# Splitting the first load of x into two column ranges and reordering the start-up work on ScalarE and VectorE around the first turned groups

A Trainium2 kernel in raw Bass, reviewed for correctness before it was run.

## The reference

~~~python
import math
import jax, jax.numpy as jnp
from jax import lax
import numpy as np
D_MODEL = 2048
BATCH = 1
SEQ = 256
DEPTH = 2
F32 = jnp.float32
ALPHA = (2.0 * DEPTH) ** 0.25
BETA = (8.0 * DEPTH) ** -0.25
RWKV_HEAD_DIM = 64
RWKV_DIM = D_MODEL // 2
RWKV_HEADS = RWKV_DIM // RWKV_HEAD_DIM
DECAY_LORA = 96
ICL_LORA = 96
GATE_LORA = 256
W_DECAY_SCALE = 0.606531
RWKV_GN_EPS = 64e-5
RWKV_SHIFT_COLS = 3 * RWKV_DIM + DECAY_LORA + ICL_LORA + GATE_LORA
GLA_HEADS = 4
GLA_VDIM = D_MODEL // 2
GLA_KDIM = GLA_VDIM // 2
GLA_DK = GLA_KDIM // GLA_HEADS
GLA_DV = GLA_VDIM // GLA_HEADS
GLA_GATE_LORA = 16
GLA_GATE_NORMALIZER = 16.0
GLA_CHUNK = 64
AB_IN = RWKV_SHIFT_COLS + 2 * GLA_KDIM + GLA_VDIM + GLA_GATE_LORA + GLA_VDIM
AB_OUT = RWKV_DIM + GLA_VDIM
DIFF_HEAD_DIM = 64
DIFF_V_DIM = 2 * DIFF_HEAD_DIM
DIFF_HEADS = D_MODEL // DIFF_V_DIM
DIFF_Q_DIM = DIFF_HEADS * 2 * DIFF_HEAD_DIM
DIFF_VDIM_TOT = DIFF_HEADS * DIFF_V_DIM
Q_BLOCK = 128
ROPE_THETA = 10000.0
D_FF = -(-(8 * D_MODEL) // (3 * 256)) * 256
N_EVEN = (DEPTH + 1) // 2
N_ODD = DEPTH // 2
kernel_name = "bidir_hybrid_rwkv7_gla_diffattn_deepnorm_adaln"
def _split(z, sizes):
    idx = np.cumsum(sizes)[:-1].tolist()
    return jnp.split(z, idx, axis=-1)
def _layer_norm(x, g, b, eps=1e-5):
    xf = x.astype(F32)
    mu = jnp.mean(xf, -1, keepdims=True)
    var = jnp.mean(jnp.square(xf - mu), -1, keepdims=True)
    return ((xf - mu) * lax.rsqrt(var + eps)).astype(x.dtype) * g + b
def _rms_norm(x, g, eps=1e-5):
    xf = x.astype(F32)
    return (xf * lax.rsqrt(jnp.mean(xf * xf, -1, keepdims=True) + eps)).astype(x.dtype) * g
def _l2norm(t, eps=1e-12):
    tf = t.astype(F32)
    return (tf / jnp.maximum(jnp.sqrt(jnp.sum(tf * tf, -1, keepdims=True)), eps)).astype(t.dtype)
def _centred_shift(z):
    zp = jnp.pad(z, ((0, 0), (1, 1), (0, 0)))
    return 0.5 * (zp[:, :-2] + zp[:, 2:])
def _ada(c, w, b):
    mod = jax.nn.silu(c) @ w + b
    shift, scale, gate = jnp.split(mod[:, None, :], 3, axis=-1)
    return shift, scale, gate
def _rwkv7_scan(r, w, k, v, kk, a):
    dt = r.dtype
    xs = tuple(t.astype(F32) for t in (r, w, k, v, kk, a))
    def step(S, inp):
        r_t, w_t, k_t, v_t, kk_t, a_t = inp
        sa = -jnp.einsum('dbhvk,dbhk->dbhv', S, kk_t)
        S = (S * w_t[..., None, :] + sa[..., :, None] * (kk_t * a_t)[..., None, :]
             + v_t[..., :, None] * k_t[..., None, :])
        return S, jnp.einsum('dbhvk,dbhk->dbhv', S, r_t)
    S0 = jnp.zeros(r.shape[1:] + (r.shape[-1],), F32)
    _, y = lax.scan(step, S0, xs)
    return y.astype(dt)
def _rwkv7_mixer(z, mu, w0, w_up, a0, a_up, g_up, k_k, k_a, r_k, gn_g, gn_b):
    B, T, _ = z.shape
    H, N = RWKV_HEADS, RWKV_HEAD_DIM
    z = z + (_centred_shift(z) - z) * mu
    r, k, v, wd, ad, gd = _split(z, (RWKV_DIM, RWKV_DIM, RWKV_DIM, DECAY_LORA, ICL_LORA, GATE_LORA))
    w = jnp.exp(-W_DECAY_SCALE * jax.nn.sigmoid(
        w0[:, None, None, :] + jnp.einsum('btr,drc->dbtc', jnp.tanh(wd), w_up)))
    a = jax.nn.sigmoid(a0 + ad @ a_up)
    g = jax.nn.sigmoid(gd) @ g_up
    heads = lambda t: t.reshape(t.shape[:-1] + (H, N))
    kk = _l2norm(heads(k * k_k))
    k = k * (1.0 + (a - 1.0) * k_a)
    r_h, k_h, v_h, a_h, w_h = heads(r), heads(k), heads(v), heads(a), heads(w)
    tm = lambda t: jnp.moveaxis(t, 1, 0)
    def both(t):
        t = tm(t)
        return jnp.stack([t, t[::-1]], axis=1)
    w_t = jnp.stack([tm(w_h[0]), tm(w_h[1])[::-1]], axis=1)
    y = _rwkv7_scan(both(r_h), w_t, both(k_h), both(v_h), both(kk), both(a_h))
    y = jnp.moveaxis(y[:, 0] + y[::-1, 1], 0, 1)
    y = _layer_norm(y, gn_g.reshape(H, N), gn_b.reshape(H, N), eps=RWKV_GN_EPS)
    y = y + jnp.sum(r_h * k_h * r_k, -1, keepdims=True) * v_h
    return y.reshape(B, T, RWKV_DIM) * g
def _gla_chunked(q, k, v, log_g):
    dt = v.dtype
    q, k, v, log_g = (t.astype(F32) for t in (q, k, v, log_g))
    T = q.shape[-2]
    n = T // GLA_CHUNK
    chunk = lambda t: t.reshape(t.shape[:-2] + (n, GLA_CHUNK, t.shape[-1]))
    q, k, v, log_g = chunk(q), chunk(k), chunk(v), chunk(log_g)
    b = lax.cumsum(log_g, axis=log_g.ndim - 2)
    b_last = b[..., -1:, :]
    qb = q * jnp.exp(b)
    kb = k * jnp.exp(-b)
    mask = jnp.tril(jnp.ones((GLA_CHUNK, GLA_CHUNK), bool))
    att = jnp.where(mask, jnp.einsum('...nid,...njd->...nij', qb, kb), 0.0)
    o = jnp.einsum('...nij,...njv->...niv', att, v)
    kv = jnp.einsum('...ncd,...ncv->...ndv', k * jnp.exp(b_last - b), v)
    decay = jnp.exp(b_last[..., 0, :])
    def step(S, inp):
        dec, kv_n = inp
        return S * dec[..., :, None] + kv_n, S
    S0 = jnp.zeros(kv.shape[:-3] + kv.shape[-2:], F32)
    _, S_prev = lax.scan(step, S0, (jnp.moveaxis(decay, -2, 0), jnp.moveaxis(kv, -3, 0)))
    S_prev = jnp.moveaxis(S_prev, 0, -3)
    o = o + jnp.einsum('...ncd,...ndv->...ncv', qb, S_prev)
    return o.reshape(o.shape[:-3] + (T, o.shape[-1])).astype(dt)
def _gla_mixer(q, k, v, gg, og, gate_up, gate_b, norm_g):
    B, T, _ = q.shape
    H = GLA_HEADS
    log_g = jax.nn.log_sigmoid(jnp.einsum('btr,drc->dbtc', gg, gate_up)
                               + gate_b[:, None, None, :]) / GLA_GATE_NORMALIZER
    def heads(t, dh):
        return jnp.swapaxes(t.reshape(t.shape[:-1] + (H, dh)), -3, -2)
    qh = heads(q, GLA_DK) * (GLA_DK ** -0.5)
    kh, vh, gh = heads(k, GLA_DK), heads(v, GLA_DV), heads(log_g, GLA_DK)
    flip = lambda t: t[..., ::-1, :]
    both = lambda t: jnp.stack([t, flip(t)])
    o = _gla_chunked(both(qh), both(kh), both(vh), jnp.stack([gh[0], flip(gh[1])]))
    o = o[0] + flip(o[1])
    o = _rms_norm(o, norm_g)
    o = jnp.swapaxes(o, 1, 2).reshape(B, T, GLA_VDIM)
    return o * jax.nn.silu(og)
def _mixer_ab(h, w_in, w_out, mu, w0, w_up, a0, a_up, g_up, k_k, k_a, r_k, gn_g, gn_b,
              gate_up, gate_b, norm_g):
    z = h @ w_in
    z_a, q, k, v, gg, og = _split(z, (RWKV_SHIFT_COLS, GLA_KDIM, GLA_KDIM, GLA_VDIM, GLA_GATE_LORA, GLA_VDIM))
    y_a = _rwkv7_mixer(z_a, mu, w0, w_up, a0, a_up, g_up, k_k, k_a, r_k, gn_g, gn_b)
    y_b = _gla_mixer(q, k, v, gg, og, gate_up, gate_b, norm_g)
    return jnp.concatenate([y_a, y_b], -1) @ w_out
def _rope_tables(T, d, dtype):
    inv = ROPE_THETA ** (-jnp.arange(0, d, 2, dtype=F32) / d)
    ang = jnp.arange(T, dtype=F32)[:, None] * inv[None, :]
    return jnp.cos(ang).astype(dtype), jnp.sin(ang).astype(dtype)
def _apply_rope(x, cos, sin):
    cos, sin = cos[:, None, None, :], sin[:, None, None, :]
    x1, x2 = jnp.split(x, 2, axis=-1)
    return jnp.concatenate([x1 * cos - x2 * sin, x2 * cos + x1 * sin], -1)
def _lambda_init(layer):
    return 0.8 - 0.6 * math.exp(-0.3 * layer)
def _mixer_c(h, w_in, w_out, lam_params, subln_g, lambda_init):
    B, T, _ = h.shape
    H, d = DIFF_HEADS, DIFF_HEAD_DIM
    q, k, v = _split(h @ w_in, (DIFF_Q_DIM, DIFF_Q_DIM, DIFF_VDIM_TOT))
    q = q.reshape(B, T, H, 2, d)
    k = k.reshape(B, T, H, 2, d)
    v = v.reshape(B, T, H, DIFF_V_DIM)
    cos, sin = _rope_tables(T, d, q.dtype)
    q, k = _apply_rope(q, cos, sin), _apply_rope(k, cos, sin)
    lp = lam_params.astype(F32)
    lam = jnp.exp(jnp.sum(lp[0] * lp[1])) - jnp.exp(jnp.sum(lp[2] * lp[3])) + lambda_init
    scale = d ** -0.5
    q_blocks = jnp.moveaxis(q.reshape(B, T // Q_BLOCK, Q_BLOCK, H, 2, d), 1, 0)
    def block(q_blk):
        s = jnp.einsum('bqhcd,bkhcd->bhcqk', q_blk, k, preferred_element_type=F32) * scale
        p = jax.nn.softmax(s, axis=-1)
        p = p[:, :, 0] - lam * p[:, :, 1]
        return jnp.einsum('bhqk,bkhv->bqhv', p.astype(v.dtype), v)
    o = lax.map(block, q_blocks)
    o = jnp.moveaxis(o, 0, 1).reshape(B, T, H, DIFF_V_DIM)
    o = _rms_norm(o, subln_g) * (1.0 - lambda_init)
    return o.reshape(B, T, DIFF_VDIM_TOT) @ w_out
def _swiglu(h, w_in, w_out):
    gate, up = jnp.split(h @ w_in, 2, axis=-1)
    return (jax.nn.silu(gate) * up) @ w_out
def setup_inputs(seed: int = 0) -> dict:
    key = jax.random.key(seed)
    ks = iter(jax.random.split(key, 40))
    nrm = lambda shape, s: jax.random.normal(next(ks), shape, F32) * s
    D = D_MODEL
    return {
        "x": nrm((BATCH, SEQ, D), 1.0),
        "c": nrm((BATCH, D), 1.0),
        "ada_w": nrm((DEPTH, 2, D, 3 * D), 0.2 * D ** -0.5),
        "ada_b": nrm((DEPTH, 2, 3 * D), 0.01),
        "ln_g": 1.0 + nrm((DEPTH, 2, D), 0.02),
        "ln_b": nrm((DEPTH, 2, D), 0.02),
        "ffn_w_in": nrm((DEPTH, D, 2 * D_FF), D ** -0.5),
        "ffn_w_out": nrm((DEPTH, D_FF, D), BETA * D_FF ** -0.5),
        "ab_w_in": nrm((N_EVEN, D, AB_IN), D ** -0.5),
        "ab_w_out": nrm((N_EVEN, AB_OUT, D), BETA * AB_OUT ** -0.5),
        "rwkv_mu": jax.random.uniform(next(ks), (N_EVEN, RWKV_SHIFT_COLS), F32),
        "rwkv_w0": jax.random.uniform(next(ks), (N_EVEN, 2, RWKV_DIM), F32, -4.0, 1.0),
        "rwkv_w_up": nrm((N_EVEN, 2, DECAY_LORA, RWKV_DIM), 0.1),
        "rwkv_a0": nrm((N_EVEN, RWKV_DIM), 0.5),
        "rwkv_a_up": nrm((N_EVEN, ICL_LORA, RWKV_DIM), ICL_LORA ** -0.5),
        "rwkv_g_up": nrm((N_EVEN, GATE_LORA, RWKV_DIM), GATE_LORA ** -0.5),
        "rwkv_k_k": 0.85 + nrm((N_EVEN, RWKV_DIM), 0.1),
        "rwkv_k_a": 1.0 + nrm((N_EVEN, RWKV_DIM), 0.1),
        "rwkv_r_k": nrm((N_EVEN, RWKV_HEADS, RWKV_HEAD_DIM), 0.1),
        "rwkv_gn_g": 1.0 + nrm((N_EVEN, RWKV_DIM), 0.02),
        "rwkv_gn_b": nrm((N_EVEN, RWKV_DIM), 0.02),
        "gla_gate_up": nrm((N_EVEN, 2, GLA_GATE_LORA, GLA_KDIM), GLA_GATE_LORA ** -0.5),
        "gla_gate_b": nrm((N_EVEN, 2, GLA_KDIM), 1.0),
        "gla_norm_g": 1.0 + nrm((N_EVEN, GLA_DV), 0.02),
        "diff_w_in": nrm((N_ODD, D, 2 * DIFF_Q_DIM + DIFF_VDIM_TOT), D ** -0.5),
        "diff_w_out": nrm((N_ODD, DIFF_VDIM_TOT, D), BETA * DIFF_VDIM_TOT ** -0.5),
        "diff_lambda": nrm((N_ODD, 4, DIFF_HEAD_DIM), 0.1),
        "diff_subln_g": 1.0 + nrm((N_ODD, DIFF_V_DIM), 0.02),
    }
def reference(x, c, ada_w, ada_b, ln_g, ln_b, ffn_w_in, ffn_w_out, ab_w_in, ab_w_out,
              rwkv_mu, rwkv_w0, rwkv_w_up, rwkv_a0, rwkv_a_up, rwkv_g_up, rwkv_k_k, rwkv_k_a,
              rwkv_r_k, rwkv_gn_g, rwkv_gn_b, gla_gate_up, gla_gate_b, gla_norm_g,
              diff_w_in, diff_w_out, diff_lambda, diff_subln_g):
    for i in range(DEPTH):
        j = i // 2
        shift, scale, gate = _ada(c, ada_w[i, 0], ada_b[i, 0])
        h = x * (1.0 + scale) + shift
        if i % 2 == 0:
            y = _mixer_ab(h, ab_w_in[j], ab_w_out[j], rwkv_mu[j], rwkv_w0[j], rwkv_w_up[j],
                          rwkv_a0[j], rwkv_a_up[j], rwkv_g_up[j], rwkv_k_k[j], rwkv_k_a[j],
                          rwkv_r_k[j], rwkv_gn_g[j], rwkv_gn_b[j],
                          gla_gate_up[j], gla_gate_b[j], gla_norm_g[j])
        else:
            y = _mixer_c(h, diff_w_in[j], diff_w_out[j], diff_lambda[j], diff_subln_g[j],
                         _lambda_init(i))
        x = _layer_norm(ALPHA * x + (1.0 + gate) * y, ln_g[i, 0], ln_b[i, 0])
        shift, scale, gate = _ada(c, ada_w[i, 1], ada_b[i, 1])
        h = x * (1.0 + scale) + shift
        y = _swiglu(h, ffn_w_in[i], ffn_w_out[i])
        x = _layer_norm(ALPHA * x + (1.0 + gate) * y, ln_g[i, 1], ln_b[i, 1])
    return x
_drawn_inputs = setup_inputs
def setup_inputs(seed=0):
    import zlib
    import numpy as np
    out = dict(_drawn_inputs(seed))
    spreads = {}
    factors = {'ada_b': 3.552,
     'rwkv_w_up': 4.433,
     'rwkv_k_k': 7.293,
     'rwkv_k_a': 3.36,
     'rwkv_gn_g': 8.0,
     'rwkv_gn_b': 8.0,
     'gla_gate_up': 3.569,
     'gla_norm_g': 8.0,
     'diff_subln_g': 8.0}
    for name, (base, spread) in spreads.items():
        noise = np.random.default_rng([zlib.crc32(name.encode()), seed]).standard_normal(out[name].shape)
        drawn = base * np.exp(spread * noise) if base else spread * noise
        out[name] = __import__('jax').numpy.asarray(drawn.astype(out[name].dtype))
    for name, factor in factors.items():
        out[name] = (out[name] * factor).astype(out[name].dtype)
    return out
~~~

## The kernel before

This version passed the check below.

Parts that the change does not touch are left out, as marked.

~~~python
from contextlib import ExitStack
import numpy as np
import concourse.bass as bass
from concourse import mybir
ALU = mybir.AluOpType
ACT = mybir.ActivationFunctionType
F32 = mybir.dt.float32
F32R = mybir.dt.float32r
AX_X = mybir.AxisListType.X
P = 128
D = 2048
SEQ = 256
NT = SEQ // P
KT = D // P
W = 512
UK = 4
D_FF = 5632
FG = D_FF // W
HN = 64
RW = D // 2
PAIRS = RW // P
LORA = 96
GATE = 256
Z_WD = 3 * RW
Z_AD = Z_WD + LORA
Z_GD = Z_AD + LORA
Z_Q = Z_GD + GATE
GH = 4
DK = 128
DV = 256
Z_K = Z_Q + GH * DK
Z_V = Z_K + GH * DK
Z_GG = Z_V + GH * DV
GLORA = 16
Z_OG = Z_GG + GLORA
Z = Z_OG + GH * DV
ABC = -(-Z // W)
CH = 64
NCH = SEQ // CH
NU = 2 * NCH
LEVELS = 5
HB = 32
DH = 16
ALPHA = (2.0 * 2) ** 0.25
DECAY = 0.606531
LAMBDA_INIT = 0.8 - 0.6 * float(np.exp(-0.3))
EPS = 1e-5
GN_EPS = 64e-5
T_LN_G, T_LN_B = 0, 64
T_MU, T_W0, T_A0, T_KK, T_KA, T_RK, T_GNG, T_GNB = 128, 156, 172, 180, 188, 196, 204, 212
T_GB, T_NG, T_SUB, T_C = 220, 228, 230, 231
T_ADA = 247
T_N = T_ADA + 192
TABS = (0, 128, 247, 343, 439)
C_ID, C_ONES, C_HEADS, C_SCORE, C_GLA, C_LEVEL, C_RESET, C_COS, C_SIN = (
    0, 128, 256, 384, 640, 896, 896 + 2 * CH + 8 * HB, 896 + 2 * CH + 8 * HB + SEQ, 896 + 2 * CH + 8 * HB + SEQ + 64)
C_I2 = C_SIN + 64
C_FOLD = C_I2 + CH
C_OWN = C_FOLD + P
C_N = C_OWN + CH
# ... lines 61 to 94 left out
def build_trunk(nc, x_in, c_in, ada_w, ada_b, ln_g, ln_b, ffn_w_in, ffn_w_out, ab_w_in, ab_w_out,
# ... lines 96 to 98 left out
    with ExitStack() as ctx:
        def sb(name, shape, dt=F32, stack=ctx):
            return stack.enter_context(nc.sbuf_tensor("s_" + name, shape, dt))
        def sem(name):
            return ctx.enter_context(nc.semaphore(name))
# ... lines 104 to 161 left out
        R_GB = sb("R_GB", [P, 2, NU, P], stack=r2)
        R_AT = sb("R_AT", [P, 2, NU, 2, CH], stack=r2)
        R_VV = sb("R_VV", [P, 2, NCH, CH], stack=r2)
        R_D = sb("R_D", [P, NU, CH], stack=r2)
        R_C0 = sb("R_C0", [P, NU, CH], stack=r2)
        R_W = sb("R_W", [P, NU, HB], stack=r2)
        R_V = sb("R_V", [P, NU, HB], stack=r2)
        R_Q = sb("R_Q", [P, NU, HB], stack=r2)
        R_WF = sb("R_WF", [P, NU, CH], stack=r2)
        R_U = sb("R_U", [P, NU, CH], stack=r2)
        R_S = sb("R_S", [P, NCH - 1, 2, CH], stack=r2)
        R_X = sb("R_X", [P, 2, CH], stack=r2)
# ... lines 174 to 200 left out
        L_S = adawf[:, 1024:2560].rearrange("p (d c n) -> p d c n", d=2, n=DV)
# ... lines 202 to 209 left out
        R_KR = rawf[:, 0:3 * NU * P].rearrange("p (b u n) -> p b u n", b=3, n=P)
        R_GA = rawf[:, 3 * NU * P:6 * NU * P].rearrange("p (b u n) -> p b u n", b=3, n=P)
        R_up = rawf[:, 6 * NU * P:6 * NU * P + 5 * P].rearrange("p (a n) -> p a n", n=P)
        R_lora = rawf[:, 6 * NU * P + 5 * P:6 * NU * P + 5 * P + 4 * SEQ].rearrange("p (j t) -> p j t", t=SEQ)
        R_AB = [xf[:, 8 + 4 * b:12 + 4 * b].rearrange("p k (u s n) -> p (k u) s n", s=2, n=CH) for b in range(2)]
# ... lines 215 to 218 left out
        pa = ctx.enter_context(nc.psum_tensor("pa", [P, 2, W], F32))
        pb = ctx.enter_context(nc.psum_tensor("pb", [P, 2, W], F32))
        py = ctx.enter_context(nc.psum_tensor("py", [P, 2, W], F32))
        pt = ctx.enter_context(nc.psum_tensor("pt", [P, 2, W], F32))
# ... lines 223 to 249 left out
        PA_SKIP = {0: 0, C_DIFF: C_DIFF - (17 + FG)}
        BLOCKS = ((0, 0), (1, 0), (0, 1), (1, 1), (2, 0), (0, 2), (1, 2), (2, 1), (0, 3), (1, 3), (2, 2), (2, 3))
        TURNED = tuple(b for b, (j, g) in enumerate(BLOCKS) if j < 2)
        HEAD_AT = (10, 12, 14, 16, 18, 20, 22, 24, 30, 32, 34, 36, 42, 43, 44, 45)
        PAIR_AT = (19, 24, 31, 36, 43, 44, 47, 48)
        PAIR_SOON = 4
        PART_AT = (7, 9, 11, 13, 15, 17, 19, 21, 23, 25, 27, 28, 29, 30, 31, 33)
        UNITS = 4 * len(BLOCKS)
        OUT_UNITS = ((0, 0), (0, 1), (0, 2), (1, 0), (1, 1), (1, 2), (0, 3), (1, 3),
                     (2, 0), (2, 1), (2, 2), (2, 3), (3, 0), (3, 1), (3, 2), (3, 3))
        OUT_GATE, OUT_LOAD = 53, 53
# ... lines 261 to 266 left out
        JOBS = (0, 4)
        BLOCK_ORDER = (ABC - 1, *range(ABC - 1))
        FIRST_UNITS = 4 * ABC
        QK = KT // 4
        JOB_STEPS = 1 + len(JOBS) * 17
        EARLY = sorted([(ABC * s + 2 + i, s + 1, i) for s in range(3) for i in range(8)]
                       + [(q, 4, i) for i, q in enumerate((13, 14, 24, 26, 27, 37, 39, 40))]
                       + [(q, 5, i) for i, q in enumerate(range(43, 51))])
        EARLY_AT = [q for q, g, i in EARLY]
        EARLY_IN = [sum(32 if g < 4 else 16 for q, g, i in EARLY[slot::2]) for slot in range(2)]
        ROW_LOADS = 32
        ROWS_IN = {-2: 2, -1: 2, 0: 4, 1: 4, 2: 4, 3: 2, 4: 4, 5: 4, 6: 4, 7: 2}
        PART_STEPS = JOB_STEPS + 2 * len(EARLY) - 48
        PART_IN = [n + 16 * (ROW_LOADS // 2) - 16 * 24 for n in EARLY_IN]
        FIRST_JOBS = len(JOBS) + 5 - 3
# ... lines 282 to 463 left out
        def high(act, c, s, width=W):
            act.wait_ge(raw_in[s], c * 16 + (16 * len(JOBS) + 16))
            act.wait_ge(unit_done, c * 4 + s + 1)
            act.activation(wh[:, s % 2, :, 0:width], raw[:, s, :, 0:width], ACT.Copy).then_inc(hi_done, 1)
        def low(dve, c, s, width=W):
            dve.wait_ge(hi_done, c * 4 + s + 1)
            dve.tensor_tensor(wl[:, s % 2, :, 0:width], raw[:, s, :, 0:width],
# ... lines 471 to 581 left out
        def fold_cols(pe, g, n, bank=None):
            bank = pt[:, 1] if bank is None else bank
            pe.wait_ge(fold_ready, n)
            pe.wait_ge(ada_out, g + FIRST_JOBS)
            pe.matmul(bank[:, 0:64], cst[:, C_FOLD:C_FOLD + P], folded[:], start=True, stop=True).then_inc(ada_cols, 1)
        def fold_store(dve, g, bank=None):
            bank = pt[:, 1] if bank is None else bank
            dve.wait_ge(ada_cols, g + (FIRST_JOBS + 1))
            for b in range(4):
# ... lines 591 to 594 left out
        def cond_cols(pe, j, first=False, bank=None):
            pe.wait_ge(ada_step, j * 17 + 18)
            if not first:
                pe.wait_ge(ada_out, j)
            bank = pt[:, 1] if bank is None else bank
            for m in range(4):
                mm = pe.matmul(bank[:, m:m + 1], asum[:, m * P:(m + 1) * P], ones[:, 0:1], start=(m == 0),
                               stop=True, skip_group_check=True)
            mm.then_inc(ada_cols, 1)
        def cond_store(dve, j, bank=None):
            bank = pt[:, 1] if bank is None else bank
            at = JOBS[j] * 4
            dve.wait_ge(ada_cols, j + 1)
            dve.tensor_tensor(ada_flat[:, at:at + 4], bank[:, 0:4], tab[:, T_ADA + at:T_ADA + at + 4],
                              ALU.add).then_inc(ada_out, 1)
        def multiply(pe, c, s, lhs, bank, width=W, start=True, stop=True, tile0=None, k0=None,
                     free=None, groups=None, first=None, mid=None):
            if first is None:
                pe.wait_ge(lo_done, c * 4 + s + 5)
            hi, lo = lhs
            for i in range(NT):
                if free is not None:
                    pe.wait_ge(free[0], free[1] * 2 + 1 + i)
                for k in range(UK):
                    if first is not None and i == 0 and k == 0:
                        pe.wait_ge(lo_first, first)
                    if first is not None and i == 0 and k == 2:
                        pe.wait_ge(lo_done, c * 4 + s + 5)
                    if groups is not None and i == 0 and k % 2 == 0:
                        pe.wait_ge(h_lo, groups + k // 2 + 1)
                    kk = (k0 if k0 is not None else UK * s) + k
                    a_hi, a_lo = hi[:, kk, i * P:(i + 1) * P], lo[:, kk, i * P:(i + 1) * P]
                    w_hi, w_lo = wh[:, s % 2, k, 0:width], wl[:, s % 2, k, 0:width]
# ... lines 628 to 630 left out
                    mm = pe.matmul(o, a_lo, w_hi, start=False, stop=stop and k == UK - 1)
                if i == 0 and tile0 is not None:
                    mm.then_inc(tile0, 1)
                if i == 0 and mid is not None:
                    mid()
            mm.then_inc(unit_done, 1)
        def project(pe, c, n, lhs, done, free, bank, width=W, call=None, between=None, ready=None, mid=None):
            for s in range(4):
                if ready is not None:
                    pe.wait_ge(ready, 2 * s + 2)
                multiply(pe, c, s, lhs, bank, width, start=(s == 0), stop=(s == 3), tile0=done if s == 3 else None,
                         free=(free, n) if s == 0 else None, groups=None if call is None else 8 * call + 2 * s,
                         first=call if s == 0 else None, mid=None if mid is None else lambda s=s: mid(s))
                if between is not None:
                    between(s)
        def turn_bank(call, g):
            return (py, pb, pt)[g % 3] if call else pb if g == 1 else (py, pt)[g % 2]
        def turn_pe(pe, call, groups):
            for g in groups:
# ... lines 650 to 656 left out
                for j in range(2):
                    for i in range(NT):
                        mm = pe.transpose(turn_bank(call, g)[:, j, i * P:(i + 1) * P],
                                          xt[:, i, (2 * g + j) * P:(2 * g + j + 1) * P], ident)
                mm.then_inc(tr_done, 1)
        def turn_project(pe, call, c, n):
            turn_pe(pe, call, range(0, 3))
            project(pe, c, n, (hth, htl), pa_done, pa_free, pa, call=call,
                    mid=lambda s: turn_pe(pe, call, (range(3, 4), range(4, 6), range(6, 8), ())[s]))
        def turn_act(act, call, c, groups=range(0, 8)):
            shift = small[:, 16:32] if call else ada[:, 0, 0:16]
            for g in groups:
# ... lines 669 to 680 left out
                if g == 3 and call:
                    high(act, c, 2)
                if g == 5 and call:
                    high(act, c, 3)
        def factors_dve(dve, sub):
            dve.tensor_scalar(small[:, 0:16], ada[:, sub, 16:32], 1.0, None, ALU.add)
            dve.drain()
            if sub:
                g, b = T_LN_G + 16 * (sub - 1), T_LN_B + 16 * (sub - 1)
                dve.tensor_tensor(small[:, 16:32], small[:, 0:16], tab[:, b:b + 16], ALU.mult)
                dve.drain()
                dve.tensor_tensor(small[:, 16:32], small[:, 16:32], ada[:, sub, 0:16], ALU.add)
                dve.tensor_tensor(small[:, 0:16], small[:, 0:16], tab[:, g:g + 16], ALU.mult)
                dve.drain()
        def first_factors(dve, s):
            dve.drain()
            dve.tensor_scalar(small[:, QK * s:QK * s + QK], ada[:, 0, KT + QK * s:KT + QK * s + QK], 1.0, None, ALU.add)
            dve.drain()
        def turn_dve(dve, call, c, part=None):
            shift = small[:, 16:32] if call else ada[:, 0, 0:16]
            def normal(q):
                if q == 0:
                    dve.wait_ge(end_rstd, call)
                cols = slice(q * W, (q + 1) * W)
                for i in range(NT):
                    ins = dve.tensor_scalar(xt[:, i, cols], xt[:, i, cols], small[:, 88 + 2 * i:89 + 2 * i],
                                            small[:, 38 + i:39 + i], ALU.subtract, ALU.mult)
                ins.then_inc(x_ready, 1)
            def scaled(g):
                k = 2 * g
                dve.wait_ge(tr_done, call * 8 + g + 1)
                if g >= 2:
                    dve.wait_ge(h_lo, call * 8 + g - 1)
                dve.tensor_scalar(htmp[:, g % 2, 0], turn_bank(call, g)[:, 0, 0:SEQ], small[:, k:k + 1], shift[:, k:k + 1],
                                  ALU.mult, ALU.add).then_inc(h_scaled, 1)
            def lower(g):
                dve.wait_ge(h_hi, call * 8 + g + 1)
                dve.tensor_tensor(htl[:, 2 * g:2 * g + 2, :], htmp[:, g % 2],
                                  hth[:, 2 * g:2 * g + 2, :].bitcast(F32), ALU.subtract).then_inc(h_lo, 1)
            def two_groups(g):
                scaled(g)
                scaled(g + 1)
                lower(g)
                lower(g + 1)
            if part is not None:
                two_groups(2 * part)
                return
            normal(0)
            normal(1)
            scaled(0)
            low_first(dve, c, 0)
            lower(0)
            scaled(1)
            low_first(dve, c, 1)
            lower(1)
            for g in (2, 4, 6):
                if g == 4:
                    normal(2)
                    normal(3)
                if g > 2:
                    low(dve, c, g // 2)
                scaled(g)
                lower(g)
                if g == 2:
                    low(dve, c, 1)
                scaled(g + 1)
                lower(g + 1)
# ... lines 748 to 779 left out
        def end_block(dve, n, q):
# ... lines 781 to 789 left out
            for i in range(NT):
                dve.scalar_tensor_tensor(xt[:, i, cols], xt[:, i, cols], ALPHA, ysum[:, i, cols], ALU.mult, ALU.add)
            dve.drain()
            for i in range(NT):
                dve.bn_stats(stats[:, i, q], xt[:, i, cols])
        def end_last(dve, i, bank, free, scale):
            cols = slice(3 * W, 4 * W)
            dve.tensor_tensor(ysum[:, i, cols], bank, gate_bc[:, cols], ALU.mult).then_inc(free, 1)
            dve.drain()
            dve.scalar_tensor_tensor(xt[:, i, cols], xt[:, i, cols], scale, ysum[:, i, cols], ALU.mult, ALU.add)
            dve.drain()
            dve.bn_stats(stats[:, i, 3], xt[:, i, cols])
        def end_dve(dve, n):
            dve.drain()
# ... lines 804 to 811 left out
        def end_norm(pool, n):
            pool.wait_ge(end_var, n + 1)
            pool.tensor_tensor(small[:, 38:40], small[:, 34:36], small[:, 95:96].to_broadcast((P, NT)),
                               ALU.pow).then_inc(end_rstd, 1)
        def end_pool(pool, n, between=None):
            pool.wait_ge(ln_in, n * 32 + 32)
            quarters = [(i, slice(q * W, (q + 1) * W)) for q in range(4) for i in range(NT)]
            for m, (i, cols) in enumerate(quarters):
                if m == 0:
                    pool.wait_ge(h_lo, 8 * n + (12 if between is not None else 16))
                    pool.sem_inc(passed, 1)
                elif between is not None and m in (4, 6):
                    pool.wait_ge(h_lo, 8 * n + 10 + m)
                    pool.sem_inc(passed, 1)
                pool.tensor_tensor(xt[:, i, cols], xt[:, i, cols], lng[:, cols], ALU.mult)
            pool.drain()
            if between is not None:
                for i, cols in quarters[4:8]:
                    pool.tensor_tensor(xt[:, i, cols], xt[:, i, cols], lnb[:, cols], ALU.add)
                pool.drain().then_inc(x_partly, 1)
                between()
                quarters = quarters[0:4]
            for i, cols in quarters:
                pool.tensor_tensor(xt[:, i, cols], xt[:, i, cols], lnb[:, cols], ALU.add)
            pool.drain().then_inc(x_scaled, 1)
        def out_sp(sp, c0, wv, first=0):
# ... lines 838 to 844 left out
                    if q or s >= ahead:
                        high(act, c0 + q, s)
                    if q and s == 0:
                        bank = pa if q > 1 else py
                        act.wait_ge(pa_done, n0 + q)
                        act.activation(ysum[:, 0, (q - 1) * W:q * W], bank[:, 0], ACT.Copy).then_inc(pa_free, 1)
                        act.wait_ge(unit_done, (c0 + q) * 4 + 2)
                        act.activation(ysum[:, 1, (q - 1) * W:q * W], bank[:, 1], ACT.Copy).then_inc(pa_free, 1)
                    g = 4 * q + s - 3
                    if 0 <= g < 4:
                        gate_act(act, n, g, pb[:, g % 2])
        def out_dve(dve, c0, n0, n, ahead=0):
            for q in range(4):
                for s in range(4):
                    if q or s >= ahead:
                        low(dve, c0 + q, s)
                    if q and s == 2:
                        if n == 0:
                            dve.wait_ge(x_in_sem, 32)
                        dve.wait_ge(pa_free, 2 + 2 * (n0 + q))
                        end_block(dve, n, q - 1)
            dve.wait_ge(pa_done, n0 + 4)
            end_last(dve, 0, pa[:, 0], pa_free, ALPHA)
            dve.wait_ge(unit_done, (c0 + 4) * 4 + 2)
            end_last(dve, 1, pa[:, 1], pa_free, ALPHA)
        def out_pe(pe, c0, n0, n, last):
            for q in range(4):
                for s in range(4):
                    if q == 0 and s == 0:
                        continue
                    if q == 0:
                        pe.wait_ge(split_lo, 2 * s + 2)
                    multiply(pe, c0 + q, s, (hth, htl), pa if q else py, start=(s == 0), stop=(s == 3),
                             tile0=pa_done if s == 3 else None, free=(pa_free, n0 + q) if s == 0 and q > 1 else None,
                             mid=last if (q, s) == (0, 1) else None)
                    if (q, s) == (0, 2):
                        pe.wait_ge(head_done, GH)
# ... lines 882 to 961 left out
        def ffn_dve(dve, c0, f, u0, n_end, p0):
# ... lines 963 to 984 left out
            for n in range(4, 8):
                low(dve, c0 + n // 4, n % 4)
            low(dve, c0 + 2, 0)
            product(0, c0, f)
            product(1, c0, f)
            lower(f)
            dve.wait_ge(ysum_zero, 1 if f == 0 else 2)
            def step(g, pair=None, odd=0, last=False):
# ... lines 993 to 996 left out
                for n in range(1, 8):
                    low(dve, c + n // 4, n % 4)
                    if pair is not None:
                        part(n - 1)
                low(dve, c + 2, 0)
                product(0, c, g + f)
                product(1, c, g + f)
                for q in range(1, 4):
                    low(dve, c + 2, q)
                    add(c + 2, q - 1, g * 4 + (u0 - 4 + q - 1))
                    if q < 3 and pair is not None and not odd:
                        part(6 + q)
                    if q == 2 and last:
# ... lines 1010 to 1012 left out
                    if q == 3 and odd and not last:
                        fold_sum(dve)
                low(dve, c + 3, 0)
                add(c + 2, 3, g * 4 + (u0 - 1))
                if last:
# ... lines 1018 to 1033 left out
            for q in range(1, 4):
                low(dve, c0 + 32, q)
                add(c0 + 32, q - 1, u0 + 40 + q - 1)
                end_block(dve, n_end, q - 1)
# ... lines 1038 to 1041 left out
            for i in range(NT):
                dve.scalar_tensor_tensor(xt[:, i, cols], xt[:, i, cols], ALPHA, ysum[:, i, cols], ALU.mult, ALU.add)
            dve.drain()
            dve.wait_ge(py_done, u0 + 44)
# ... lines 1046 to 1048 left out
        def ffn_pe(pe, c0, f, u0, n, p0):
            def turn(g):
# ... lines 1051 to 1056 left out
                mm.then_inc(gu_turned, 1)
            def output(c, u, g, lhs=(guh, gul), between=None):
                pe.wait_ge(gul_ready, g + 1)
                for q in range(4):
                    multiply(pe, c, q, lhs, py, tile0=py_done, k0=0, free=(py_free, u + q))
                    if between is not None:
                        between(q)
            turn_project(pe, n, c0, n_of[f])
            project(pe, c0 + 1, f, (hth, htl), pb_done, pb_free, pb)
            turn(f)
            def step(g, last=None):
# ... lines 1068 to 1070 left out
                project(pe, c + 1, g + f, (hth, htl), pb_done, pb_free, pb)
                output(c + 2, g * 4 + (u0 - 4), g + (f - 1), between=last)
                if last is None:
                    turn(g + f)
            def last(q):
# ... lines 1076 to 1097 left out
        LASTW = Z - (ABC - 1) * W
# ... lines 1099 to 1109 left out
            yield T_W0, rwkv_w0[0].rearrange("a (k p) -> (a k) p", p=P)
            yield T_A0, rwkv_a0[0].rearrange("(k p) -> k p", p=P)
            yield T_KK, rwkv_k_k[0].rearrange("(k p) -> k p", p=P)
            yield T_KA, rwkv_k_a[0].rearrange("(k p) -> k p", p=P)
            yield T_RK, rwkv_r_k[0].rearrange("(k h) n -> k (h n)", h=2)
            yield T_GNG, rwkv_gn_g[0].rearrange("(k p) -> k p", p=P)
            yield T_GNB, rwkv_gn_b[0].rearrange("(k p) -> k p", p=P)
            yield T_GB, gla_gate_b[0].rearrange("a (k p) -> (a k) p", p=P)
            yield T_NG, gla_norm_g[0].rearrange("(k p) -> k p", p=P)
            yield T_SUB, diff_subln_g[0:1, :]
            ab = ada_b.rearrange("a b (k p) -> (a b k) p", p=P)
            yield T_ADA, ab[0:96]
            yield T_ADA + 96, ab[96:192]
        @block.sync
        def _(sp):
            for j, job in enumerate(JOBS):
                for s in range(4):
                    load_first(sp, j, s, cond[0, job, s])
            sp.dma_start(xt[:], x_in[0].rearrange("(i p) d -> p i d", p=P)).then_inc(x_in_sem, 16)
            for q in range(FIRST_UNITS):
                c, s = block_of(q)
                if q < 4:
                    sp.wait_ge(ada_step, len(JOBS) * 17 + (4 * q - 12))
                load_unit(sp, q // 4, q % 4, ab_w[s, :, :, c * W:c * W + width_of(c)], width_of(c), first=q < 4)
                if q == 4:
                    sp.dma_start(cst[:, C_HEADS:C_N], consts[:, C_HEADS:C_N]).then_inc(const_in, 16)
                for n in range(len(EARLY)):
                    if q == (EARLY_AT[n - 2] + 3 if n >= 2 else n + 1):
                        early_load(sp, n)
            for b in range(ROW_LOADS):
                if b == ROW_LOADS - 1:
                    sp.wait_ge(rk_turned, PAIRS)
                    sp.dma_start(L_up[0:GLORA], gla_gate_up[0].rearrange("a r n -> r a n")).then_inc(gla_in, 16)
                row_load(sp, b)
            ab_wo = ab_w_out[0].rearrange("(s i p) n -> s p i n", p=P, i=UK)
            sp.wait_ge(tail_done, PAIRS)
            for s in range(4):
                load_unit(sp, 13, s, ab_wo[s, :, :, 0:W])
            out_sp(sp, 13, ab_wo, first=1)
            ffn_sp(sp, C_FFN0, 0, 48, 5)
            dw = diff_w_in[0].rearrange("(s i p) n -> s p i n", p=P, i=UK)
            for u in range(48):
                j, g = BLOCKS[u // 4]
# ... lines 1153 to 1166 left out
            for half in range(2):
                for i in range(NT):
                    sp.wait_ge(out_ready, 2 * half + i + 1)
                    cols = slice(half * D // 2, (half + 1) * D // 2)
                    sp.dma_start(out_v[:, i, cols], xt[:, i, cols]).then_inc(out_sem, 16)
            sp.wait_ge(out_sem, 64)
        @block.gpsimd
        def _(pool):
# ... lines 1175 to 1228 left out
            def norm(m):
# ... lines 1230 to 1235 left out
                pool.tensor_tensor(s[:, :, 18:20], s[:, :, 22:24], s[:, :, 12:14], ALU.mult).then_inc(at_rstd, 1)
            def turned_block(b, between=None):
                pool.wait_ge(pa_free, 2 + 2 * (17 + FG + b + 1))
                pool.sem_inc(passed, 1)
                rotate(pool, b, 0)
                if between is not None:
                    norm(between)
                rotate(pool, b, 1)
            end_pool(pool, 1, between=lambda: (turned_block(0), turned_block(1)))
            turned_block(2)
            turned_block(3)
            norm(0)
            turned_block(5, between=1)
            turned_block(6)
            norm(2)
            turned_block(8, between=3)
            turned_block(9)
            for m in range(4, DH // 2):
                norm(m)
            end_norm(pool, 2)
            end_pool(pool, 2)
            pool.memset(ysum[:], 0.0).then_inc(ysum_zero, 1)
            end_norm(pool, 3)
        @block.scalar
        def _(act):
            act.dma_start(cst[:, 0:C_HEADS], consts[:, 0:C_HEADS]).then_inc(const_in, 16)
            act.dma_start(rows[0:KT, 4], c_in[0].rearrange("(k p) -> k p", p=P)).then_inc(const_in, 16)
            act.wait_ge(rows_zero, 1)
            for n, (col, src) in enumerate(vectors()):
                if n == 6:
                    act.wait_ge(tab_turned, 1)
                    act.activation(silu_c[:], pa[:, 1, 0:KT], ACT.Silu).then_inc(silu_ready, 1)
                tile = max(i for i in range(4) if TABS[i] <= col)
                r = col - TABS[tile]
                act.dma_start(rows[r:r + src.shape[0], tile, 0:src.shape[1]], src).then_inc(rows_in, 16)
            act.wait_ge(tab_turned, 2)
            act.activation(tab[:], pa[:, 0, 0:T_N], ACT.Copy).then_inc(tab_copied, 1)
            high(act, 0, 0)
            high(act, 0, 1)
            turn_act(act, 0, 0, range(0, 2))
            def rounded(q):
                high(act, q // 4, q % 4, width_of(block_of(q)[0]))
            def first_bank(q):
                return (pa, pb)[q % 2]
            def front_part(q):
                c = block_of(q)[0]
                return z[:, 0, c * W:c * W + width_of(c)], first_bank(q)[:, 0, 0:width_of(c)]
            for q in range(FIRST_UNITS):
                c, s = block_of(q)
                if q % ABC == ABC - 2 and s < 3:
                    turn_act(act, 0, 0, range(2 * s + 2, 2 * s + 4))
                part, bank = front_part(q)
                act.wait_ge(in_done, q + 1)
                act.activation(part, bank, ACT.Copy).then_inc(z0_out, 1)
                if ABC <= q + 2 < FIRST_UNITS:
                    part, bank = front_part(q + 2)
                    act.wait_ge(z0_out, q + 1)
                    act.activation(bank, part, ACT.Copy).then_inc(z0_seeded, 1)
# ... lines 1294 to 1568 left out
            act.wait_ge(split_lo, 8)
            act.dma_start(xt[:], x_in[0].rearrange("(i p) d -> p i d", p=P)).then_inc(x_in_sem, 16)
            out_act(act, 13, 13, 0, ahead=4)
            high(act, C_FFN0, 0)
            high(act, C_FFN0, 1)
            turn_act(act, 1, C_FFN0)
            ffn_act(act, C_FFN0, 0, 17, 1)
            high(act, C_DIFF, 0)
            high(act, C_DIFF, 1)
            turn_act(act, 2, C_DIFF)
            act.wait_ge(x_ready, 8)
            act.dma_start(A_lam[0:1, 0:256], diff_lambda.rearrange("a b n -> a (b n)")).then_inc(lam_in, 16)
# ... lines 1581 to 1668 left out
            high(act, C_FFN1, 0)
            high(act, C_FFN1, 1)
            turn_act(act, 3, C_FFN1)
            ffn_act(act, C_FFN1, FG, n_of[FG], 3)
        @block.vector
        def _(dve):
            dve.sem_inc(lo_done, 4)
            dve.sem_inc(ada_step, 1)
            dve.wait_ge(silu_ready, 1)
            for j in range(len(JOBS)):
                cond_unit(dve, j, 0)
                cond_unit(dve, j, 1)
                if j:
                    dve.wait_ge(tab_copied, 1)
                    cond_store(dve, j - 1)
                cond_unit(dve, j, 2)
                cond_unit(dve, j, 3)
                cond_sum(dve, j, first=j == 0)
            low(dve, 0, 0)
            cond_store(dve, len(JOBS) - 1)
            first_factors(dve, 0)
            turn_dve(dve, 0, 0, part=0)
            def summed(q):
                c = block_of(q)[0]
                cols = slice(c * W, c * W + width_of(c))
                dve.wait_ge(unit_done, q + 3)
                dve.wait_ge(z1_out, min(q - ABC + 1, ABC))
                dve.tensor_tensor(z[:, 1, cols], z[:, 1, cols], (pa, pb)[q % 2][:, 1, 0:width_of(c)],
                                  ALU.add).then_inc(z1_summed, 1)
            for q in range(FIRST_UNITS):
                s, m = divmod(q, ABC)
                if q:
                    low(dve, q // 4, q % 4, width_of(block_of(q)[0]))
                if q - 2 >= ABC:
                    summed(q - 2)
                if s < 3 and m == ABC - 3:
                    quarter_store(dve, s + 1)
                    first_factors(dve, s + 1)
                if s < 3 and m == ABC - 1:
                    turn_dve(dve, 0, 0, part=s + 1)
                if q == 43:
                    half_store(dve, 4)
# ... lines 1711 to 2016 left out
            states(3)
            low(dve, 13, 0)
            gated(2)
            split_low(2)
            split_low(3)
            low(dve, 13, 1)
            split_low(4)
            split_low(5)
            gated(3)
            split_low(6)
            low(dve, 13, 2)
            split_low(7)
            low(dve, 13, 3)
            out_dve(dve, 13, 13, 0, ahead=4)
            end_dve(dve, 0)
            turn_dve(dve, 1, C_FFN0)
            ffn_dve(dve, C_FFN0, 0, 0, 1, 48)
            end_dve(dve, 1)
            turn_dve(dve, 2, C_DIFF)
            def lam_products():
                dve.wait_ge(lam_in, 16)
# ... lines 2038 to 2098 left out
            for w in range(3, UNITS + 16):
# ... lines 2100 to 2112 left out
                if o < 15:
                    low(dve, C_DIFF + (w + 1) // 4 if o < -1 else C_OUT1 + (o + 1) // 4, (w + 1) % 4)
                if w - 3 in PAIR_AT[0:PAIR_SOON]:
                    normed(PAIR_AT.index(w - 3))
# ... lines 2117 to 2144 left out
            end_dve(dve, 2)
            turn_dve(dve, 3, C_FFN1)
            ffn_dve(dve, C_FFN1, FG, 44, 3, 144)
            end_dve(dve, 3)
            dve.wait_ge(ln_in, 4 * 32)
            def centred(i, half):
                x, cols = xt[:, i, half * D // 2:(half + 1) * D // 2], slice(half * D // 2, (half + 1) * D // 2)
                dve.scalar_tensor_tensor(x, x, small[:, 88 + 2 * i:89 + 2 * i], lng[:, cols], ALU.subtract, ALU.mult)
            def finished(i, half):
                x, cols = xt[:, i, half * D // 2:(half + 1) * D // 2], slice(half * D // 2, (half + 1) * D // 2)
                dve.scalar_tensor_tensor(x, x, small[:, 38 + i:39 + i], lnb[:, cols], ALU.mult, ALU.add).then_inc(out_ready, 1)
            centred(0, 0)
# ... lines 2157 to 2167 left out
        def _(pe):
# ... lines 2169 to 2178 left out
            cond_cols(pe, 1)
            pe.wait_ge(x_in_sem, 16)
            turn_pe(pe, 0, range(0, 2))
            def first_unit(q):
# ... lines 2183 to 2193 left out
                        pe.wait_ge(*((z1_out, q - 1) if q - 2 < ABC else (z1_summed, q - 1 - ABC)))
                    for k in range(UK):
                        a_hi, a_lo = hth[:, UK * s + k, i * P:(i + 1) * P], htl[:, UK * s + k, i * P:(i + 1) * P]
                        w_hi, w_lo = wh[:, q % 2, k, 0:width], wl[:, q % 2, k, 0:width]
                        o, seeded = bank[:, i, 0:width], s > 0 and i == 0
                        pe.matmul(o, a_hi, w_hi, start=k == 0 and not seeded, stop=False, skip_group_check=seeded)
                        pe.matmul(o, a_hi, w_lo, start=False, stop=False, skip_group_check=seeded)
                        mm = pe.matmul(o, a_lo, w_hi, start=False, stop=k == UK - 1, skip_group_check=seeded)
                    mm.then_inc(unit_done if i else in_done, 1)
            for q in range(FIRST_UNITS):
                s, m = divmod(q, ABC)
                first_unit(q)
                if q == ABC:
                    pe.wait_ge(const_in, 48)
                if s < 3 and m == ABC - 4:
                    early_cols(pe, s + 1)
                if s < 3 and m == ABC - 3:
                    pe.wait_ge(ada_out, len(JOBS) + s + 1)
                    turn_pe(pe, 0, range(2 * s + 2, 2 * s + 4))
                if q in (41, FIRST_UNITS - 1):
                    early_cols(pe, 4 if q == 41 else 5)
            pe.wait_ge(z0_out, FIRST_UNITS)
            pe.wait_ge(z1_summed, FIRST_UNITS - ABC)
            pe.sem_inc(pa_done, ABC)
            pe.sem_inc(pa_free, 2 * ABC)
            for j, (a, b) in enumerate(((Z_WD, Z_AD), (Z_AD, Z_GD), (Z_GD, Z_GD + P), (Z_GD + P, Z_Q))):
                for i in range(NT):
                    at = (j % 2) * SEQ + i * P
                    mm = pe.transpose(py[0:b - a, j // 2, at:at + P], z[:, i, a:b], ident)
            mm.then_inc(lora_turned, 1)
            row_products(pe, 0)
            row_products(pe, 1)
            pe.wait_ge(lora_ready, 3)
            def two(out_, lhs, rhs, start=False):
                for r in (slice(0, CH), slice(CH, P)):
                    mm = pe.matmul(out_[r], lhs[r], rhs[r], start=start, stop=True, skip_group_check=True)
                return mm
# ... lines 2231 to 2763 left out
INPUTS = ["x", "c", "ada_w", "ada_b", "ln_g", "ln_b", "ffn_w_in", "ffn_w_out", "ab_w_in", "ab_w_out",
# ... lines 2765 to 2767 left out
def kernel(**inputs):
# ... lines 2769 to 2772 left out
    for name in INPUTS:
        a = np.ascontiguousarray(inputs[name])
        arrays[f"in_{name}"] = a
        args.append(nc.dram_tensor(f"in_{name}", a.shape, mybir.dt.from_np(a.dtype), kind="ExternalInput").ap())
    arrays["in_constants"] = constants()
    args.append(nc.dram_tensor("in_constants", (P, C_N), F32, kind="ExternalInput").ap())
    out = nc.dram_tensor("out_0", (1, SEQ, D), F32, kind="ExternalOutput").ap()
# ... lines 2780 to 2783 left out
~~~

## The change

The change shortens the start of the kernel. Only the first 512 columns of `x` are loaded before the first weight units, because the first two turned groups need no more. The other columns follow after the fourth weight unit, and TensorE waits for them just before it turns groups 2 and 3. ScalarE rounds groups 0 and 1 before the second weight unit, and VectorE fits `low(dve, 0, 0)` between scaling these groups and taking their low parts.

~~~diff
--- before.py
+++ after.py
@@ -695,9 +695,9 @@
         def first_factors(dve, s):
             dve.drain()
             dve.tensor_scalar(small[:, QK * s:QK * s + QK], ada[:, 0, KT + QK * s:KT + QK * s + QK], 1.0, None, ALU.add)
             dve.drain()
-        def turn_dve(dve, call, c, part=None):
+        def turn_dve(dve, call, c, part=None, between=None):
             shift = small[:, 16:32] if call else ada[:, 0, 0:16]
             def normal(q):
                 if q == 0:
                     dve.wait_ge(end_rstd, call)
@@ -719,8 +719,10 @@
                                   hth[:, 2 * g:2 * g + 2, :].bitcast(F32), ALU.subtract).then_inc(h_lo, 1)
             def two_groups(g):
                 scaled(g)
                 scaled(g + 1)
+                if between is not None:
+                    between()
                 lower(g)
                 lower(g + 1)
             if part is not None:
                 two_groups(2 * part)
@@ -859,9 +861,9 @@
                     if q or s >= ahead:
                         low(dve, c0 + q, s)
                     if q and s == 2:
                         if n == 0:
-                            dve.wait_ge(x_in_sem, 32)
+                            dve.wait_ge(x_in_sem, 48)
                         dve.wait_ge(pa_free, 2 + 2 * (n0 + q))
                         end_block(dve, n, q - 1)
             dve.wait_ge(pa_done, n0 + 4)
             end_last(dve, 0, pa[:, 0], pa_free, ALPHA)
@@ -1124,14 +1126,17 @@
         def _(sp):
             for j, job in enumerate(JOBS):
                 for s in range(4):
                     load_first(sp, j, s, cond[0, job, s])
-            sp.dma_start(xt[:], x_in[0].rearrange("(i p) d -> p i d", p=P)).then_inc(x_in_sem, 16)
+            x_v = x_in[0].rearrange("(i p) d -> p i d", p=P)
+            sp.dma_start(xt[:, :, 0:W], x_v[:, :, 0:W]).then_inc(x_in_sem, 16)
             for q in range(FIRST_UNITS):
                 c, s = block_of(q)
                 if q < 4:
                     sp.wait_ge(ada_step, len(JOBS) * 17 + (4 * q - 12))
                 load_unit(sp, q // 4, q % 4, ab_w[s, :, :, c * W:c * W + width_of(c)], width_of(c), first=q < 4)
+                if q == 3:
+                    sp.dma_start(xt[:, :, W:D], x_v[:, :, W:D]).then_inc(x_in_sem, 16)
                 if q == 4:
                     sp.dma_start(cst[:, C_HEADS:C_N], consts[:, C_HEADS:C_N]).then_inc(const_in, 16)
                 for n in range(len(EARLY)):
                     if q == (EARLY_AT[n - 2] + 3 if n >= 2 else n + 1):
@@ -1270,10 +1275,10 @@
                 act.dma_start(rows[r:r + src.shape[0], tile, 0:src.shape[1]], src).then_inc(rows_in, 16)
             act.wait_ge(tab_turned, 2)
             act.activation(tab[:], pa[:, 0, 0:T_N], ACT.Copy).then_inc(tab_copied, 1)
             high(act, 0, 0)
+            turn_act(act, 0, 0, range(0, 2))
             high(act, 0, 1)
-            turn_act(act, 0, 0, range(0, 2))
             def rounded(q):
                 high(act, q // 4, q % 4, width_of(block_of(q)[0]))
             def first_bank(q):
                 return (pa, pb)[q % 2]
@@ -1683,12 +1688,11 @@
                     cond_store(dve, j - 1)
                 cond_unit(dve, j, 2)
                 cond_unit(dve, j, 3)
                 cond_sum(dve, j, first=j == 0)
-            low(dve, 0, 0)
             cond_store(dve, len(JOBS) - 1)
             first_factors(dve, 0)
-            turn_dve(dve, 0, 0, part=0)
+            turn_dve(dve, 0, 0, part=0, between=lambda: low(dve, 0, 0))
             def summed(q):
                 c = block_of(q)[0]
                 cols = slice(c * W, c * W + width_of(c))
                 dve.wait_ge(unit_done, q + 3)
@@ -2208,8 +2212,10 @@
                 if s < 3 and m == ABC - 4:
                     early_cols(pe, s + 1)
                 if s < 3 and m == ABC - 3:
                     pe.wait_ge(ada_out, len(JOBS) + s + 1)
+                    if s == 0:
+                        pe.wait_ge(x_in_sem, 32)
                     turn_pe(pe, 0, range(2 * s + 2, 2 * s + 4))
                 if q in (41, FIRST_UNITS - 1):
                     early_cols(pe, 4 if q == 41 else 5)
             pe.wait_ge(z0_out, FIRST_UNITS)
~~~

## The check

The check is the build for the chip, then a run in the instruction-level simulator with its race detector on. The run must end, and the outputs must be finite and agree with the reference within bounds. The ways it can end:

A. it passes
B. a data race: two accesses to the same memory (SBUF, PSUM or DRAM) that nothing orders, a PSUM bank conflict among them
C. a semaphore race: a wait that different increments can meet, or an increment or clear that is not ordered with a wait and can change what the wait sees
D. deadlock or hang: instructions wait on each other for ever, whether the build finds the cycle, the simulator stops, or the run times out
E. NaN or inf turns up in an output or on the way
F. wrong values: finite, but they differ from the reference by more than the check allows
G. a read of memory that was never written or still holds another tile's data, or an access out of bounds
H. the build refuses the kernel: no space, an operand or instruction that the hardware rules do not allow, or a check of the builder such as low-precision accumulation
I. the chip stops the program with an error

## The review, before the run

**Column coverage (safe).** `turn_pe` reads `xt[:, i, (2 * g + j) * P:...]`. Groups 0 and 1 therefore cover columns 0 to 511, which is exactly `0:W`. Groups 2 and 3 start at column 512. With ABC = 13 they are turned at q = 10, behind `pe.wait_ge(x_in_sem, 32)`. Later groups follow on the same engine. The second DMA writes columns 512 to 2047 of both row tiles. By exact footprint it is disjoint from what PE may be reading.

**New VectorE order (safe).**
- `scaled(0)` and `scaled(1)` wait only on `tr_done` (their `h_lo` wait needs g >= 2), and they write different `htmp` halves.
- `low(dve, 0, 0)` needs `hi_done` >= 1, which comes from `high(act, 0, 0)`, still ahead of `turn_act`.
- `lower(0)` and `lower(1)` need `h_hi` from `turn_act`, which the visible code now places directly after that `high`.
- `cond_store` keeps its `ada_cols` wait, and `first_factors` keeps its drains.
- `low(0, 0)` still precedes the first `h_lo` increment.

**New ScalarE order (safe).** `high(act, 0, 1)` now runs later. Its first consumer is `low(dve, 0, 1)` at q = 1, after VectorE's first `turn_dve` part. PE reaches unit 1 through `lo_done`, so no cycle appears. `wh` slots and raw slots keep their own waits.

**Totals on `x_in_sem`.** There are three DMAs of 16. The PE waits are 16 and 32, and the VectorE wait is 48 in `out_dve`. ScalarE's reload follows `split_lo` >= 8, which is downstream of all the turns. The waits at 32 and 48 each need every increment issued so far, so they are sound.

**The wait at 16 (least trusted).** Before the change, one DMA was outstanding on `x_in_sem` when PE executed `pe.wait_ge(x_in_sem, 16)`. Now SP issues `xt[:, :, 0:W]`, and at `if q == 3:` it issues `xt[:, :, W:D]` on the same semaphore. What holds SP back between the two can be counted:
- For q = 0 to 3 it waits for `ada_step` >= 34 + 4q − 12, that is 22, 26, 30 and 34.
- `ada_step` starts at 1 and gains 17 per job, so 34 means that VectorE has finished the last `cond_unit` of job 1.
- Those units consume the condition weights in `raw`. No visible line on that path waits for `x_in_sem`.

PE reaches its wait only after `cond_cols(pe, 1)`, which waits for `ada_step` >= 1·17 + 18 = 35. SP may therefore issue the second load before PE has passed its wait. Nothing orders the first load's completion, or PE's wait, before the second load's increments.

The Trainium skill's DMA page says that completion on one issuing queue is not FIFO. It also says that two DMAs in flight on one semaphore can fill a count with a mixture of their engine completions. The value 16 can thus come from part of each load, or from the second alone, while columns 0 to 511 are still landing. PE would then transpose `xt` early.

Elsewhere the kernel avoids this. `raw_in[s]` is one semaphore per slot, early loads are counted per slot, and `ln_in` is awaited in whole pairs. The third `const_in` load is placed at q == 4, the first unit not flagged `first`, where `load_unit` presumably waits for the raw slot to be released. The new load at q == 3 gets no such wait. In the run the first load may well land in good time, so values could be right, but the ordering is still missing and a race detector should report it.

**Other points.** Shapes and dtypes are unchanged and the numerics do not move. A hidden further wait on `x_in_sem` is possible but unlikely. If the detector took DMAs of one queue as ordered, the change would pass. If it used bounding ranges for strided access, the split could show as a data race.

Chances: A 21%, B 6%, C 66%, D 3%, E 0.5%, F 1.5%, G 1%, H 0.5%, I 0.5%.

Forecast: C

## The result

The version failed with a semaphore race.

~~~text
SemaphoreRace: PE (I-7469) waits for semaphore $103 x_in_sem >= 16, which can be met by SP (I-64) (incremented it to 16) and also by SP (I-77) (incremented it to 32): on hardware the wait may pass after either.
~~~

## The repair

A later version passed the same check. Against the failing version:

~~~diff
--- before.py
+++ after.py
@@ -856,19 +856,19 @@
                     if 0 <= g < 4:
                         gate_act(act, n, g, pb[:, g % 2])
         def out_dve(dve, c0, n0, n, ahead=0):
             for q in range(4):
                 for s in range(4):
                     if q or s >= ahead:
                         low(dve, c0 + q, s)
                     if q and s == 2:
                         if n == 0:
-                            dve.wait_ge(x_in_sem, 48)
+                            dve.wait_ge(x_in_sem, 32)
                         dve.wait_ge(pa_free, 2 + 2 * (n0 + q))
                         end_block(dve, n, q - 1)
             dve.wait_ge(pa_done, n0 + 4)
             end_last(dve, 0, pa[:, 0], pa_free, ALPHA)
             dve.wait_ge(unit_done, (c0 + 4) * 4 + 2)
             end_last(dve, 1, pa[:, 1], pa_free, ALPHA)
         def out_pe(pe, c0, n0, n, last):
             for q in range(4):
                 for s in range(4):
@@ -1129,19 +1129,19 @@
                     load_first(sp, j, s, cond[0, job, s])
             x_v = x_in[0].rearrange("(i p) d -> p i d", p=P)
             sp.dma_start(xt[:, :, 0:W], x_v[:, :, 0:W]).then_inc(x_in_sem, 16)
             for q in range(FIRST_UNITS):
                 c, s = block_of(q)
                 if q < 4:
                     sp.wait_ge(ada_step, len(JOBS) * 17 + (4 * q - 12))
                 load_unit(sp, q // 4, q % 4, ab_w[s, :, :, c * W:c * W + width_of(c)], width_of(c), first=q < 4)
                 if q == 3:
-                    sp.dma_start(xt[:, :, W:D], x_v[:, :, W:D]).then_inc(x_in_sem, 16)
+                    sp.dma_start(xt[:, :, W:D], x_v[:, :, W:D]).then_inc(rows_in, 16)
                 if q == 4:
                     sp.dma_start(cst[:, C_HEADS:C_N], consts[:, C_HEADS:C_N]).then_inc(const_in, 16)
                 for n in range(len(EARLY)):
                     if q == (EARLY_AT[n - 2] + 3 if n >= 2 else n + 1):
                         early_load(sp, n)
             for b in range(ROW_LOADS):
                 if b == ROW_LOADS - 1:
                     sp.wait_ge(rk_turned, PAIRS)
                     sp.dma_start(L_up[0:GLORA], gla_gate_up[0].rearrange("a r n -> r a n")).then_inc(gla_in, 16)
@@ -2208,19 +2208,19 @@
                 s, m = divmod(q, ABC)
                 first_unit(q)
                 if q == ABC:
                     pe.wait_ge(const_in, 48)
                 if s < 3 and m == ABC - 4:
                     early_cols(pe, s + 1)
                 if s < 3 and m == ABC - 3:
                     pe.wait_ge(ada_out, len(JOBS) + s + 1)
                     if s == 0:
-                        pe.wait_ge(x_in_sem, 32)
+                        pe.wait_ge(rows_in, 16 * len(list(vectors())) + 16)
                     turn_pe(pe, 0, range(2 * s + 2, 2 * s + 4))
                 if q in (41, FIRST_UNITS - 1):
                     early_cols(pe, 4 if q == 41 else 5)
             pe.wait_ge(z0_out, FIRST_UNITS)
             pe.wait_ge(z1_summed, FIRST_UNITS - ABC)
             pe.sem_inc(pa_done, ABC)
             pe.sem_inc(pa_free, 2 * ABC)
             for j, (a, b) in enumerate(((Z_WD, Z_AD), (Z_AD, Z_GD), (Z_GD, Z_GD + P), (Z_GD + P, Z_Q))):
                 for i in range(NT):
~~~

## Which parts matter

Each of these was run through the same check:

- only the part of the repair at lines 865 to 865 (from `dve.wait_ge(x_in_sem, 48)`) of the failing version: failed with a semaphore race, as before
- only the part of the repair at lines 1138 to 1138 (from `sp.dma_start(xt[:, :, W:D], x_v[:, :, W:D]).then_inc(x_in_sem, 16)`) of the failing version: deadlocked ("DeadlockException: Deadlock detected! / simulate(): machine quiescent with 10 timeline(s) still parked — deadlock: /   core 0 I-1268: parked on SemWait { wait: SyncWait { sync_type: semaphore, id: 113, ant_name: Some("unit_done"), wait_mode: sem_ge_imm, wait_value: Some(54), wait_reg: None }, receive_overhead_ns: 35 }")
- only the part of the repair at lines 2217 to 2217 (from `pe.wait_ge(x_in_sem, 32)`) of the failing version: failed with a semaphore race, as before
- the repair without its part at lines 865 to 865 (from `dve.wait_ge(x_in_sem, 48)`) of the failing version: deadlocked ("DeadlockException: Deadlock detected! / simulate(): machine quiescent with 43 timeline(s) still parked — deadlock: /   core 0 I-13505: parked on DeviceAcquire { device: Engine { engine: PE, component: WAIT_STAGE }, role: OTHER, parts: DeviceParts { mask: 65535, mode: 0 } }")
- the repair without its part at lines 1138 to 1138 (from `sp.dma_start(xt[:, :, W:D], x_v[:, :, W:D]).then_inc(x_in_sem, 16)`) of the failing version: failed with a semaphore race, as before
- the repair without its part at lines 2217 to 2217 (from `pe.wait_ge(x_in_sem, 32)`) of the failing version: deadlocked ("DeadlockException: Deadlock detected! / simulate(): machine quiescent with 10 timeline(s) still parked — deadlock: /   core 0 I-1268: parked on SemWait { wait: SyncWait { sync_type: semaphore, id: 113, ant_name: Some("unit_done"), wait_mode: sem_ge_imm, wait_value: Some(54), wait_reg: None }, receive_overhead_ns: 35 }")

## Why

**The fault.** The change put two start-up loads on one semaphore where only one had been; ScalarE's later reload of `xt` also counts there. SP issues `sp.dma_start(xt[:, :, 0:W], x_v[:, :, 0:W]).then_inc(x_in_sem, 16)`. At `if q == 3:` it issues `sp.dma_start(xt[:, :, W:D], x_v[:, :, W:D]).then_inc(x_in_sem, 16)`. PE kept `pe.wait_ge(x_in_sem, 16)` before `turn_pe(pe, 0, range(0, 2))`.

With nothing that makes SP wait for the first load, that wait is sound only if the second load cannot add to the count before PE has passed it. The visible gates run the other way:

- SP's gate at q = 3 is `ada_step` >= 34 + (12 − 12) = 34.
- PE first runs `cond_cols(pe, 1)`, which waits for `ada_step` >= 17 + 18 = 35, and only then reaches its wait at 16.
- No visible line makes SP wait for PE to have passed that wait.

So the second load may be in flight while PE is still to wait. This is the tool's message: the wait at 16 can be met by SP I-64, which took the count to 16, and also by SP I-77, which took it to 32. The simulator saw the increments in the wanted order; the checker objects that nothing enforces it.

**The repair.** Line 1138 removes the race by counting the second load on `rows_in`. Until ScalarE's reload of `xt`, after `split_lo` >= 8, only the first load increments `x_in_sem`. That is the arrangement of the version that passed before. Every run shown that leaves 1138 unrepaired fails with the semaphore race.

The other two lines do not cure the race; they follow the moved count.

- **Line 2217.** PE must wait for the second load where it is now counted. Without this, `pe.wait_ge(x_in_sem, 32)` stands at q = 10 (s = 0, m = ABC − 3). The count there is 16, and the next increment is ScalarE's reload, much later in code order. At q = 11 ScalarE calls `turn_act` for groups 2 and 3, which PE has not turned. So PE waits for the reload, and ScalarE cannot reach it. Both runs that move the load but keep this wait deadlock, and print the same waiter on `unit_done` >= 54. With PE stopped at q = 10, that waiter is a consequence.
- **Line 865.** `x_in_sem` now ends at 16 + 16 = 32, so VectorE's wait for 48 could never be met. The run without this part deadlocks. The new value, 32, is the one from before the change.

All three parts are needed together. It is a real cure: the wait at 16 has one possible source again, and the wait on `rows_in` is for `16 * len(list(vectors())) + 16`, the loads of `vectors()` plus this one.

Sharing `rows_in` is sound if its earlier waits are past when the new load is issued. The order shown suggests this: VectorE waits for `tab_copied` between the second and third `cond_unit` of job 1, and ScalarE gives it only after `tab_turned` >= 2. SP's `ada_step` >= 34 comes after that, if the steps count as 17 per job. The earlier waits on `rows_in` are in lines left out, so the passing check is the firmer evidence. A new semaphore for the second load should serve as well (not run).

The new `between` hook, the earlier `turn_act` and the moved `low(dve, 0, 0)` have nothing to do with the fault: the repair leaves them alone and passes.

**Not settled.** No run shows wrong values. The waits inside `load_unit` are not printed, but the tool's report implies that none of them closes the gap.

## On a chip

Harm on a chip is possible: the Trainium skill's DMA page says that two DMAs in flight on one semaphore can fill a count with a mixture of their engine completions, so PE could transpose columns 0 to 511 before all of them have landed. The first load is issued well before the second, so this may be rare, and no run above shows a wrong value.

## The review in hindsight

The forecast was right. The deciding step set SP's gate against PE's: `ada_step` >= 34 for the second load, 35 before PE's wait at 16. It then asked what held the second load until PE had passed, and found no line. The review treated the earlier arrival of the first load as luck and kept its finding apart from the likely values, which is why it chose C and not F or A. The comparison with `const_in`, whose third load sits one trip later, rested on a presumption about `load_unit`, and it said so.

One clause probably goes too far: "or from the second alone, while columns 0 to 511 are still landing". If both loads spread over the same 16 engines, as their 128 partitions suggest, the DMA page's strongly ordered semaphore write makes each engine's second increment follow its first load's data. Sixteen from the second load would then imply that the first had landed. The mixture, with some engines done twice and others not at all, is enough for the finding.

## What to carry to other kernels

When one load is split into two, check every existing wait on its semaphore: for a wait at the first part's value, ask what holds the second part back until that wait has passed. If nothing does, and its issuer does not wait for the first part before issuing it, add such a wait, or count the second part elsewhere and check the waits there in the same way. Compare the issuer's last gate with the waiter's last gate in numbers; earlier issue on the same queue is not an order of completion. When an increment moves to another semaphore, move its waits and correct every later total on the old one: here each left-over value became a deadlock.
